# A change to a kernel

A Trainium2 kernel in raw Bass. Each change is traced through the code before it is run; then its result is given, and at the end why.

## The inputs

From the reference program:

~~~python
D_MODEL = 1024
BATCH = 1
SEQ = 2048
DEPTH = 2
DEC_BATCH = 8
DEC_SEQ = 4
PAST_LEN = 1024
PAGE_SIZE = 128
N_A_LAYERS = DEPTH // 2
N_B_LAYERS = DEPTH - N_A_LAYERS
D_A = 2 * D_MODEL
POOL_WINDOWS = (2, 4, 8, 16)
N_POOL_GROUPS = len(POOL_WINDOWS)
G_A = D_A // N_POOL_GROUPS
POOL_BUF = max(POOL_WINDOWS) - 1
N_HEADS = 8
HEAD_DIM = D_MODEL // N_HEADS // 2
KD = 2 * HEAD_DIM
VD = 2 * HEAD_DIM
D_B = N_HEADS * VD
Q_BLOCK = 128
SCALE = HEAD_DIM ** -0.5
EPS = 1e-6
kernel_name = 'yoco_pool_diffattn_decode_step'
_drawn_inputs = setup_inputs
def setup_inputs(seed: int = 0) -> dict:
    key = jax.random.key(seed)
    ks = jax.random.split(key, 32)
    n_pages = PAST_LEN // PAGE_SIZE
    n_used = DEC_BATCH * n_pages
    n_pool = (n_used * 5) // 4
    nrm = jax.random.normal
    f32 = jnp.float32
    page_table = jax.random.permutation(ks[0], n_pool)[:n_used].astype(jnp.int32).reshape(DEC_BATCH, n_pages)
    return {
        'x_prompt': nrm(ks[1], (BATCH, SEQ, D_MODEL), f32),
        'x_sample': nrm(ks[2], (DEC_BATCH, DEC_SEQ, D_MODEL), f32),
        'cache_k': nrm(ks[3], (n_pool, PAGE_SIZE, N_HEADS, KD), f32),
        'cache_v': nrm(ks[4], (n_pool, PAGE_SIZE, N_HEADS, VD), f32),
        'state_pool': nrm(ks[5], (N_A_LAYERS, DEC_BATCH, POOL_BUF, D_A), f32),
        'page_table': page_table,
        'norm_a_g': 1.0 + 0.02 * nrm(ks[6], (N_A_LAYERS, D_MODEL), f32),
        'w_in_a': nrm(ks[7], (N_A_LAYERS, D_MODEL, 2 * D_A), f32) * D_MODEL ** -0.5,
        'w_map_a': nrm(ks[8], (N_A_LAYERS, N_POOL_GROUPS, G_A, G_A), f32) * G_A ** -0.5,
        'scale_a': 1.0 + 0.02 * nrm(ks[9], (N_A_LAYERS, D_A), f32),
        'w_out_a': nrm(ks[10], (N_A_LAYERS, D_A, D_MODEL), f32) * D_A ** -0.5,
        'norm_kv_g': 1.0 + 0.02 * nrm(ks[11], (D_MODEL,), f32),
        'w_kv': nrm(ks[12], (D_MODEL, N_HEADS * (KD + VD)), f32) * D_MODEL ** -0.5,
        'norm_b_g': 1.0 + 0.02 * nrm(ks[13], (N_B_LAYERS, D_MODEL), f32),
        'w_in_b': nrm(ks[14], (N_B_LAYERS, D_MODEL, 2 * D_B), f32) * D_MODEL ** -0.5,
        'lambda_q1': 0.1 * nrm(ks[15], (N_B_LAYERS, HEAD_DIM), f32),
        'lambda_k1': 0.1 * nrm(ks[16], (N_B_LAYERS, HEAD_DIM), f32),
        'lambda_q2': 0.1 * nrm(ks[17], (N_B_LAYERS, HEAD_DIM), f32),
        'lambda_k2': 0.1 * nrm(ks[18], (N_B_LAYERS, HEAD_DIM), f32),
        'subln_g': 1.0 + 0.02 * nrm(ks[19], (N_B_LAYERS, VD), f32),
        'w_out_b': nrm(ks[20], (N_B_LAYERS, D_B, D_MODEL), f32) * D_B ** -0.5,
        'norm_f_g': 1.0 + 0.02 * nrm(ks[21], (D_MODEL,), f32),
    }
def setup_inputs(seed=0):
    import zlib
    import numpy as np
    out = dict(_drawn_inputs(seed))
    spreads = {}
    factors = {'norm_a_g': 2.753,
     'scale_a': 5.222,
     'norm_kv_g': 2.834,
     'norm_b_g': 5.712,
     'lambda_q1': 2.794,
     'lambda_k1': 3.835,
     'lambda_q2': 2.983,
     'lambda_k2': 6.024,
     'subln_g': 8.0,
     'norm_f_g': 2.721}
    for name, (base, spread) in spreads.items():
        noise = np.random.default_rng([zlib.crc32(name.encode()), seed]).standard_normal(out[name].shape)
        drawn = base * np.exp(spread * noise) if base else spread * noise
        out[name] = __import__('jax').numpy.asarray(drawn.astype(out[name].dtype))
    for name, factor in factors.items():
        out[name] = (out[name] * factor).astype(out[name].dtype)
    return out
~~~

## The kernel

This version passes the check below. Parts that the changes do not touch are left out, as marked.

~~~python
import math
from contextlib import ExitStack
import numpy as np
import concourse.bass as bass
from concourse import mybir
ALU = mybir.AluOpType
ACT = mybir.ActivationFunctionType
F32 = mybir.dt.float32
F32R = mybir.dt.float32r
I32 = mybir.dt.int32
AX_X = mybir.AxisListType.X
ds = bass.ds
P = 128
EPS = 1e-6
class Chain:
    def __init__(self, engine, sem, base, steps=None):
        self.engine, self.sem, self.base, self.n, self.steps = engine, sem, base, 0, steps
# ... lines 18 to 27 left out
class Memory:
    def __init__(self, nc, ctx, part):
        self.nc, self.ctx, self.part, self.sems = nc, ctx, part, []
    def sb(self, name, shape, dt=F32):
        return self.ctx.enter_context(self.nc.sbuf_tensor(f"{self.part}_{name}", shape, dt))
    def ps(self, name, shape, dt=F32):
        return self.ctx.enter_context(self.nc.psum_tensor(f"{self.part}_{name}", shape, dt))
    def sem(self, name):
        s = self.ctx.enter_context(self.nc.semaphore(f"{self.part}_{name}"))
        self.sems.append(s)
        return s
# ... lines 39 to 52 left out
FIRST = max(WINDOWS)
WROW = len(DOUBLINGS) + 1 + FIRST
def setup(nc, D, K):
    NFB = K["stateT"].shape[1]
    rows = D["state_pool"].shape[1] * D["state_pool"].shape[2]
    with ExitStack() as ctx:
# ... lines 59 to 61 left out
        state_in, made, turned, taken, scale_in = (m.sem(n) for n in ("state_in", "made", "turned", "taken", "scale_in"))
# ... lines 63 to 70 left out
        def _(pool):
            ident, win = K["ident"], K["win"]
# ... lines 73 to 102 left out
def prep(nc, part, blocks, ident, xh, xl, gain, width):
    NB, KC = len(blocks), width // P
    with ExitStack() as ctx:
# ... lines 106 to 112 left out
        g_in, summed, stat, rooted, scaled, turned, hi, lo = (
# ... lines 114 to 169 left out
FREE = 1
# ... lines 171 to 179 left out
def pool_layer(nc, half, D, K, xh, xl, T, prompt, t0, carry_in, carry_out):
    KC = xh.shape[1]
    w_in, w_map = D["w_in_a"][0], D["w_map_a"][0]
    DA = w_in.shape[1] // 2
    NG = w_map.shape[0]
# ... lines 185 to 187 left out
    NB = D["state_pool"].shape[1]
    TS = sample // NB if sample else 0
    NCH = -(-T // 512)
    CW = T // NCH
    SEG = HIST + prompt + 1
    EW = SEG + (NB * (HIST + TS) if sample else 0)
    with ExitStack() as ctx:
# ... lines 195 to 203 left out
        first = m.sb("first", [P, FIRST])
# ... lines 205 to 214 left out
        def src(kind, g):
# ... lines 216 to 219 left out
        def _(sp):
            def load(kind, g):
                sp.dma_start(wst[kind][:, :, :], src(kind, g)).then_inc(w_in_sem[kind], 16)
            def store(g, j):
                sp.wait_ge(taken_dve, FREE + g * GC + j + 1)
                sp.dma_start(D["gatedT"][ds(g * GA + j * P, P), t0:t0 + T], gated[j % 2][:, :]
                             ).then_inc(out_sem[j % 2], 16)
# ... lines 227 to 251 left out
        def _(act):
# ... lines 253 to 259 left out
            def take(g, i):
# ... lines 261 to 283 left out
                new = a[:, full, rest:CW]
# ... lines 285 to 306 left out
        def _(dve):
# ... lines 308 to 345 left out
            def group(g, last):
                c = Chain(dve, seq, g * STEPS, STEPS)
                dve.wait_ge(pooled, FREE + g * GC)
# ... lines 349 to 359 left out
            dve.sem_inc(pooled, FREE)
            dve.sem_inc(taken_dve, FREE)
# ... lines 362 to 366 left out
        def _(pe):
            pe.sem_inc(mm, FREE)
            with pe.Fori(0, NG) as g:
                for i, (kind, j) in enumerate(UNITS):
                    pe.wait_ge(lo, g * NU + i + 1)
                    if kind == "m" and j == 0:
                        pe.wait_ge(pooled, FREE + g * GC + GC)
                    before = (i - 2) % NU
                    if UNITS[before][0] == "m":
                        pe.wait_ge(taken_dve, FREE + g * GC + (BY_DVE[before] if i >= 2 else 0))
                    else:
                        pe.wait_ge(taken_act, FREE + g * 2 * GC + (BY_ACT[before] if i >= 2 else 0))
# ... lines 379 to 385 left out
def tails(nc, D, K, new):
    NFB = K["tails"].shape[1]
    rows = HIST + new
    NB, TS = D["pool_sample"].shape[1], new // D["pool_sample"].shape[1]
    with ExitStack() as ctx:
# ... lines 391 to 393 left out
        turned, taken, out = m.sem("turned"), m.sem("taken"), m.sem("out")
        block = m.block()
        @block.tensor
        def _(pe):
            for q in range(NFB // 4):
                if q >= 2:
                    pe.wait_ge(taken, q - 1)
                for j in range(4):
                    x = pe.transpose(pt[q % 2][0:rows, j, :], K["tails"][:, 4 * q + j, :], K["ident"][:, :])
                x.then_inc(turned, 1)
        @block.vector
        def _(dve):
            for q in range(NFB // 4):
                dve.wait_ge(turned, q + 1)
                dve.tensor_copy(t[:, 4 * q * P:4 * (q + 1) * P].rearrange("r (j n) -> r j n", j=4),
                                pt[q % 2][0:rows, :, :]).then_inc(taken, 1)
        @block.sync
        def _(sp):
            n = 1
            sp.dma_start(D["pool_sample"][0, :, 0:HIST - TS, :], D["state_pool"][0, :, TS:HIST, :]).then_inc(out, 16)
            sp.wait_ge(taken, NFB // 4)
            sp.dma_start(D["pool_prompt"][0, 0], t[0:HIST, :]).then_inc(out, 16)
            for b in range(NB):
                sp.dma_start(D["pool_sample"][0, b, HIST - TS:HIST, :], t[HIST + TS * b:HIST + TS * (b + 1), :]).then_inc(out, 16)
            sp.wait_ge(out, 16 * (2 + NB))
def out_layer(nc, D, full, rest, rows_x):
    w = D["w_out_a"][0]
    KC, N = w.shape[0] // P, w.shape[1]
    LK = 2
    with ExitStack() as ctx:
# ... lines 424 to 431 left out
        w_sem, g_sem, x_sem, out_sem = ([m.sem(f"{n}{i}") for i in range(2)] for n in ("w_in", "g_in", "x_in", "out"))
        w_hi, w_lo, g_hi, g_lo, mm, added = (m.sem(n) for n in ("whi", "wlo", "ghi", "glo", "mm", "added"))
# ... lines 434 to 438 left out
        def _(sp):
            def load_g(b, s, n):
                sp.dma_start(gst[s][:, :, 0:n], gv[:, :, ds(b * P, n)]).then_inc(g_sem[s], 16)
            def load_x(b, s, n):
                src = D["x_prompt"][0, ds(b * P, n), :] if n == P else rows_x
                sp.dma_start(xs[s][0:n, :], src).then_inc(x_sem[s], 16)
# ... lines 445 to 452 left out
            def step(i, s, n):
                sp.wait_ge(added, 2 * i + s + 1)
                dst = D["x1"][ds((2 * i + s) * P, P), :]
                sp.dma_start(dst, xs[s][:, :]).then_inc(out_sem[s], 16)
                if n:
                    sp.wait_ge(g_lo, 2 * i + s + 1)
                    load_g(2 * i + s + 2, s, n)
                    sp.wait_ge(out_sem[s], 16 * i + 16)
                    load_x(2 * i + s + 2, s, n)
# ... lines 462 to 471 left out
        def _(act):
            def split(i, s, n):
# ... lines 474 to 476 left out
                act.activation(gh[s][:, :, 0:n], gst[s][:, :, 0:n], ACT.Copy).then_inc(g_hi, 1)
            for i in range(KC // LK):
                act.wait_ge(w_sem[i % 2], 16 * (i // 2) + 16)
                act.activation(wh[:, i * LK:(i + 1) * LK, :], wst[i % 2][:, :, :], ACT.Copy).then_inc(w_hi, 1)
# ... lines 481 to 487 left out
        def _(dve):
# ... lines 489 to 491 left out
            def add(i, s, n):
                dve.wait_ge(mm, 2 * i + s + 1)
                dve.wait_ge(x_sem[s], 16 * i + 16)
                dve.tensor_tensor(xs[s][0:n, :], acc[s][0:n, :], xs[s][0:n, :], ALU.add).then_inc(added, 1)
# ... lines 496 to 511 left out
        def _(pe):
            pe.wait_ge(w_lo, KC // LK)
            def product(i, s, n, waits=True):
# ... lines 515 to 517 left out
                for k in range(KC):
                    for c in range(N // 512):
                        cols = slice(c * 512, (c + 1) * 512)
# ... lines 521 to 529 left out
def project(nc, half, D, xh, xl, T, prompt, t0, gains):
    KC = xh.shape[1]
    full, rest = prompt // P, T - prompt
    NB = full + (1 if rest else 0)
    CN = 512
    kinds = [("k", D["w_kv"], 0, 0), ("v", D["w_kv"], 1, 0), ("q", D["w_in_b"][0], 0, 1), ("z", D["w_in_b"][0], 1, 1)]
    W = D["w_kv"].shape[1] // 2
    NI = W // CN
    units = [(i, kd) for i in range(NI) for kd in kinds]
    with ExitStack() as ctx:
# ... lines 540 to 543 left out
        NS = 5
        res = [m.sb(f"res{i}", [P, CN]) for i in range(NS)]
        acc = [m.ps(f"acc{i}", [P, CN]) for i in range(NS)]
        w_sem = [m.sem(f"w_in{i}") for i in range(2)]
        taken = [m.sem(f"taken{i}") for i in range(NS)]
        out_sem = [m.sem(f"out{i}") for i in range(NS)]
        hi, lo, mm = m.sem("hi"), m.sem("lo"), m.sem("mm")
# ... lines 551 to 553 left out
        HD = D["lambda_q1"].shape[1]
        dup = [m.sb(f"twice{i}", [P, 2 * CN]) for i in range(2)]
        dup_out = [m.sem(f"twice_out{i}") for i in range(2)]
        doubled = m.sem("doubled")
# ... lines 558 to 568 left out
        def dest(kd, i, b):
            name, cols = kd[0], slice(i * CN, (i + 1) * CN)
# ... lines 571 to 574 left out
        def _(sp):
            def load(u):
                i, kd = units[u]
                src = kd[1].rearrange("(k p) n -> p k n", p=P)[:, :, kd[2] * W + i * CN:kd[2] * W + (i + 1) * CN]
                sp.dma_start(wst[u % 2][:, :, :], src).then_inc(w_sem[u % 2], 16)
            load(0)
            for u, (i, kd) in enumerate(units):
# ... lines 582 to 585 left out
                for b in range(NB):
                    s, nth, n = slot[b]
                    _, _, d, stored = plan[u, b]
                    if stored:
                        sp.wait_ge(taken[s], FREE + u * per[s] + nth + 1)
# ... lines 591 to 601 left out
        def _(pool):
            for u, (i, kd) in enumerate(units):
                for b in range(NB):
# ... lines 605 to 608 left out
                    pool.wait_ge(taken[s], FREE + u * per[s] + nth + 1)
# ... lines 610 to 624 left out
        def _(act):
            def split(u):
# ... lines 627 to 630 left out
                for k in range(KC):
                    act.activation(wh[u % 2][:, k, :], wst[u % 2][:, k, :], ACT.Copy, scale=gain[:, k:k + 1]).then_inc(hi, 1)
            split(0)
            for u, (i, kd) in enumerate(units):
                if u + 1 < len(units):
                    split(u + 1)
                if kd[0] == "z":
                    for b in range(NB):
                        s, n = take(act, u, b)
                        act.activation(res[s][0:n, :], acc[s][0:n, :], ACT.Silu).then_inc(taken[s], 1)
        @block.vector
        def _(dve):
# ... lines 643 to 649 left out
            for u, (i, kd) in enumerate(units):
                if u + 1 < len(units):
                    split(u + 1)
                if kd[0] != "z":
                    for b in range(NB):
                        s, n = take(dve, u, b)
                        dve.tensor_copy(res[s][0:n, :], acc[s][0:n, :]).then_inc(taken[s], 1)
        @block.tensor
        def _(pe):
            for t in taken:
                pe.sem_inc(t, FREE)
            with pe.Fori(0, NI) as i:
                for j in range(len(kinds)):
                    u = i * len(kinds) + j
                    pe.wait_ge(lo, u * KC + KC)
                    for b in range(NB):
                        s, nth, n = slot[b]
                        pe.wait_ge(taken[s], FREE + u * per[s] + nth)
# ... lines 668 to 671 left out
def load_columns(nc, part, pairs):
    with ExitStack() as ctx:
        m = Memory(nc, ctx, part)
        landed = m.sem("landed")
# ... lines 676 to 682 left out
BIG = -1e30
QUAD = 4
def attention(nc, D, K, S, H, LAG=2):
    NB = S // P
    HD = K["HD"]
    VD = P
    SCALE = float(HD) ** -0.5
    CH = 1024
    NSC = LAG + 1
# ... lines 692 to 699 left out
    with ExitStack() as ctx:
# ... lines 701 to 705 left out
        bias = [m.sb(f"bias{i}", [P, S]) for i in range(2)]
# ... lines 707 to 709 left out
        low = [m.sb(f"lowest{i}", [P, 4]) for i in range(NSC)]
# ... lines 711 to 713 left out
        s_ps = [m.ps(f"s{i}", [P, CH]) for i in range(2)]
        t_ps = [m.ps(f"t{i}", [P, QUAD, P]) for i in range(2)]
        o_ps = m.ps("o", [P, VD])
        x_ps = m.ps("x", [P, 4, P])
        quad_in = [m.sem(f"kq_in{p}") for p in range(2)]
        v_sem = [m.sem(f"v_in{i}") for i in range(2)]
        out_sem = [m.sem(f"o_out{i}") for i in range(2)]
        (scored, reduced, expd, combined, turned, taken, applied, o_done, x_turned, x_hi, x_lo, seq, bias_ok) = (
            m.sem(n) for n in ("scored", "reduced", "expd", "combined", "turned", "taken", "applied", "o_done",
                               "x_turned", "x_hi", "x_lo", "seq", "bias_ok"))
        made, passed, pool_passed = m.sem("made"), m.sem("passed"), m.sem("pool_passed")
# ... lines 725 to 735 left out
        def _(sp):
# ... lines 737 to 746 left out
            for s in out_sem:
                sp.sem_inc(s, 16)
# ... lines 749 to 754 left out
            def head(h, last, a=0):
# ... lines 756 to 758 left out
                for p in range(NQ):
# ... lines 760 to 762 left out
                    sp.wait_ge(o_done, FREE + h * NB + (p + 1) * QUAD)
                    dst = D["o_rows"][p * QUAD * P:(p + 1) * QUAD * P, ds(h * P, P)].rearrange("(b p) n -> p b n", p=P)
                    sp.dma_start(dst, ost[p % 2][:, :, :]).then_inc(out_sem[p % 2], 16)
# ... lines 766 to 769 left out
        def _(pool):
            dist = sc[1][:, 0, :].bitcast(I32)
            slope0 = 2.0 ** (-8.0 / H) / SCALE
            pool.iota(dist, [[1, S]], base=P - S, channel_multiplier=-1).then_inc(made, 1)
            pool.wait_ge(made, 1)
            pool.tensor_scalar(bias[0][:, :], dist, slope0, None, ALU.mult).then_inc(made, 1)
            pool.wait_ge(made, 2)
            pool.affine_select(out=bias[0][:, :], in_=bias[0][:, :], compare_op=ALU.is_ge, fill=BIG, base=S - P,
                               pattern=[[-1, S]], channel_multiplier=1).then_inc(bias_ok, 1)
            def head(h, last, a=0):
# ... lines 780 to 782 left out
                pool.wait_ge(reduced, 2 + h * NCHK)
                pool.sem_inc(pool_passed, 1)
                pool.tensor_scalar(bias[1 - a][:, :], bias[a][:, :], 2.0 ** (-8.0 / H), None, ALU.mult).then_inc(bias_ok, 1)
            pairs(pool, head)
        @block.tensor
        def _(pe):
# ... lines 789 to 799 left out
            def score(h, a, qb, which):
                if qb == 0 and 0 in which:
                    pe.wait_ge(x_lo, h * NB + NB)
                for x in which:
                    c, k0, n = chunks[qb][x]
                    idx = first_chunk[qb] + x
                    out = s_ps[idx % 2]
                    pe.wait_ge(reduced, 2 + h * NCHK + idx - 1)
                    qc = hi[a][:, 2 + c, qb * P:(qb + 1) * P]
                    for o in range(0, n, 512):
                        w = min(512, n - o)
                        keys = slice(k0 + o, k0 + o + w)
                        pe.matmul(out[:, o:o + w], qc, hi[a][:, c, keys], start=True, stop=False)
                        last = pe.matmul(out[:, o:o + w], qc, kl[a][:, c, keys], start=False, stop=True)
                    last.then_inc(scored, 1)
            def turn(h, a, qb, g):
                idx = first_group[qb] + g
                if g == 0:
                    pe.wait_ge(combined, h * NB + qb + 1)
                pe.wait_ge(taken, 2 + h * NGRP + idx - 1)
                for kb in range(g * QUAD, min((g + 1) * QUAD, qb + 1)):
                    last = pe.transpose(t_ps[idx % 2][:, kb % QUAD, :], sc[(a * NB + qb) % NSC][:, 0, kb * P:(kb + 1) * P],
                                        K["ident"][:, :])
                last.then_inc(turned, 1)
            def apply(h, a, qb, g):
                idx = first_group[qb] + g
                pe.wait_ge(taken, 2 + h * NGRP + idx + 1)
                if g == 0:
                    pe.wait_ge(o_done, FREE + h * NB + qb)
                    if qb == 0:
                        pe.wait_ge(v_sem[a], 8 * (h - a) + 16)
                for kb in range(g * QUAD, min((g + 1) * QUAD, qb + 1)):
                    last = pe.matmul(o_ps[:, :], at[idx % 4][:, kb % QUAD, :], v[a][:, kb, :], start=kb == 0, stop=kb == qb)
                last.then_inc(applied, 1)
            def out_groups(h, a, qb, gs):
                gs = list(gs)
# ... lines 836 to 841 left out
            pe.sem_inc(taken, 2)
            pe.sem_inc(reduced, 2)
            pe.sem_inc(o_done, FREE)
# ... lines 845 to 847 left out
            def head(h, last, a=0):
                for qb in range(NB):
                    nx = len(chunks[qb])
                    score(h, a, qb, range(nx // 2))
# ... lines 852 to 857 left out
                    score(h, a, qb, range(nx // 2, nx))
# ... lines 859 to 867 left out
        def _(act):
            act.sem_inc(applied, QUAD)
            def exp(h, a, qb, c):
# ... lines 871 to 873 left out
                act.wait_ge(reduced, 2 + h * NCHK + first_chunk[qb] + last + 1)
                col = 2 * ((n - 1) // CH) + c
                act.activation(sc[s][:, c, 0:n], sc[s][:, c, 0:n], ACT.Exp, scale=-1.0, bias=low[s][:, col:col + 1],
                               accum_out=sums[s][:, c:c + 1]).then_inc(expd, 1)
            def take(h, a, qb, gs):
                for g in gs:
                    idx = first_group[qb] + g
                    n = min(QUAD, qb + 1 - g * QUAD)
                    act.wait_ge(turned, h * NGRP + idx + 1)
                    act.wait_ge(applied, QUAD + h * NGRP + idx - 3)
                    act.activation(at[idx % 4][:, 0:n, :], t_ps[idx % 2][:, 0:n, :], ACT.Copy).then_inc(taken, 1)
            def result(h, a, qb):
# ... lines 886 to 889 left out
                act.activation(ost[q % 2][:, qb % QUAD, :], o_ps[:, :], ACT.Copy,
                               scale=inv[(a * NB + qb) % NSC][:, 0:1]).then_inc(o_done, 1)
            def turned_kq(h, kb, s):
                act.wait_ge(x_turned, h * NB + kb + 1)
                act.activation(hi[s][:, :, kb * P:(kb + 1) * P], x_ps[:, :, :], ACT.Copy).then_inc(x_hi, 1)
# ... lines 895 to 919 left out
        def _(dve):
            def reduce(h, a, qb, which):
                s = (a * NB + qb) % NSC
                for x in which:
                    c, k0, n = chunks[qb][x]
                    idx = first_chunk[qb] + x
                    if x == 0 and not (a == 0 and qb < NSC):
                        b, q = divmod(a * NB + qb - NSC, NB)
                        dve.wait_ge(turned, (h - a + b) * NGRP + first_group[q + 1])
                    if qb == 0 and x == 0:
                        dve.wait_ge(bias_ok, h + 1)
                    ch = k0 // CH
                    if ch:
                        dve.wait_ge(reduced, 2 + h * NCHK + idx)
                    b0 = S - (qb + 1) * P + k0
                    dve.wait_ge(scored, h * NCHK + idx + 1)
                    dve.sem_inc(passed, 1)
                    dve.tensor_tensor_reduce(sc[s][:, c, k0:k0 + n], s_ps[idx % 2][:, 0:n], bias[a][:, b0:b0 + n], -SCALE,
                                             low[s][:, 2 * ch - 2 + c:2 * ch - 1 + c] if ch else -BIG, ALU.add, ALU.min,
                                             low[s][:, 2 * ch + c:2 * ch + c + 1]).then_inc(reduced, 1)
            def combine(h, a, qb):
# ... lines 941 to 944 left out
                if not (a == 0 and qb < NSC):
                    b, q = divmod(a * NB + qb - NSC, NB)
                    dve.wait_ge(o_done, FREE + (h - a + b) * NB + q + 1)
# ... lines 948 to 952 left out
                dve.scalar_tensor_tensor(out=sc[s][:, 0, 0:n], in0=sc[s][:, 1, 0:n], scalar=coef[s][:, 0:1],
                                         in1=sc[s][:, 0, 0:n], op0=ALU.mult, op1=ALU.add).then_inc(combined, 1)
            def split_kq(h, kb, s):
                blk = slice(kb * P, (kb + 1) * P)
# ... lines 957 to 963 left out
            def head(h, last, a=0):
                for qb in range(NB):
                    nx = len(chunks[qb])
                    back = state.pop(0) if state else None
                    reduce(h, a, qb, range(nx // 2))
# ... lines 969 to 972 left out
                    reduce(h, a, qb, range(nx // 2, nx))
# ... lines 974 to 980 left out
def constants_b(nc, D, K):
    HD = D["lambda_q1"].shape[1]
    K["HD"] = HD
    with ExitStack() as ctx:
# ... lines 985 to 988 left out
        v_in, seq, exped = m.sem("v_in"), m.sem("seq"), m.sem("exped")
# ... lines 990 to 997 left out
        def _(dve):
            dve.wait_ge(v_in, 80)
            for j in range(2):
                dve.tensor_tensor_reduce(junk[:, :], vec[2 * j][:, :], vec[2 * j + 1][:, :], 1.0, 0.0, ALU.mult, ALU.add,
                                         dot[:, j:j + 1]).then_inc(seq, 1)
                dve.wait_ge(seq, j + 1)
            dve.tensor_scalar(K["gain_v"][:, :], K["gain_v"][:, :], 1.0 - LAMBDA_INIT, None, ALU.mult)
            dve.wait_ge(exped, 1)
            dve.tensor_tensor(K["neglam"][:, :], ex[:, 1:2], ex[:, 0:1], ALU.subtract).then_inc(seq, 1)
            dve.wait_ge(seq, 3)
            dve.tensor_scalar(K["neglam"][:, :], K["neglam"][:, :], -LAMBDA_INIT, None, ALU.add)
        @block.scalar
        def _(act):
            act.wait_ge(seq, 2)
            act.activation(ex[:, :], dot[:, :], ACT.Exp).then_inc(exped, 1)
def sample_attention(nc, D, K, S, H, NB, TS):
    HD = K["HD"]
    R = NB * TS
    HR = H * TS
    ROWS = 2 * HR
    NPG, PG = D["page_table"].shape[1], D["cache_k"].shape[1]
    assert PG == P
    PAST = NPG * PG
    KEYS = PAST + TS
    SCALE = float(HD) ** -0.5
    GP = 4
    NG = NPG // GP
    HH = H // 2
    with ExitStack() as ctx:
        m = Memory(nc, ctx, "smp")
        table = m.sb("table", [1, NB * NPG], I32)
        qrow, krow = m.sb("q_rows", [R, H * P]), m.sb("k_rows", [R, H * P])
        vnew = m.sb("v_new", [TS, H * P])
        qT, kn = m.sb("qT", [P, H, R]), m.sb("k_newT", [P, H, R])
        qd = m.sb("q_diag", [P, H * (ROWS + TS)])
        kp, vp = m.sb("k_page", [P, NPG, H * P]), m.sb("v_page", [P, NPG, H * P])
        kT = [m.sb(f"kT{i}", [P, H, GP * P]) for i in range(NG)]
        bias, pr = m.sb("bias", [ROWS, KEYS]), m.sb("probs", [ROWS, KEYS])
        low = m.sb("lowest", [ROWS, NG + 1])
# ... lines 1037 to 1052 stand in the diff
        (made, seq, r_turned, r_taken, q_ready, turned, scored, reduced, expd, mixed, a_turned, a_taken, applied,
         o_taken, passed) = (m.sem(n) for n in (
             "made", "seq", "r_turned", "r_taken", "q_ready", "turned", "scored", "reduced", "expd", "mixed",
             "a_turned", "a_taken", "applied", "o_taken", "passed"))
        block = m.block()
        tab_src = D["page_table"].rearrange("(o b) g -> o (b g)", o=1)
        def load_page(eng, tab, cache, b, g, dst, sem):
            n = eng.value_load(tab[0:1, ds(b * NPG + g, 1)], min_val=0, max_val=cache.shape[0] - 1)
# ... lines 1061 to 1069 stand in the diff
            sp.wait_ge(tab_in, 16)
            def load_k(b, first=False):
                for g in range(NPG):
                    if not first:
                        sp.wait_ge(turned, (b - 1) * 2 * NPG + 2 * g + 2)
                    load_page(sp, table, D["cache_k"], b, g, kp, k_in)
            def load_v(b, first=False):
                if not first:
                    sp.wait_ge(applied, b)
                for g in range(NPG):
                    load_page(sp, table, D["cache_v"], b, g, vp, v_in)
                sp.dma_start(vnew[:, :], D["v_sample"][ds(b * TS, TS), :]).then_inc(vn_in, 16)
            load_k(0, True)
            load_k(1)
            load_v(0, True)
# ... lines 1085 to 1095 stand in the diff
            rv = rows[:, :].rearrange("r (c h t) -> r c h t", c=2, h=H)
            for h in range(H):
                x = pool.memset(rv[:, :, h, :], 2.0 ** (-8.0 * (h + 1) / H) / SCALE)
            x.then_inc(made, 1)
            ti = ints[:, 0:ROWS].rearrange("r (c t) -> r c t", t=TS)
            pool.iota(ti, [[0, 2 * H], [1, TS]], base=0, channel_multiplier=0).then_inc(made, 1)
            pool.wait_ge(made, 3)
            pool.tensor_copy(rowt[:, :], ints[:, 0:ROWS]).then_inc(made, 1)
            pool.wait_ge(made, 4)
            pool.iota(ints[:, :], [[1, KEYS]], base=-PAST, channel_multiplier=0).then_inc(made, 1)
            pool.wait_ge(made, 5)
            pool.tensor_copy(bias[:, :], ints[:, :]).then_inc(made, 1)
        @block.vector
        def _(dve):
            c = Chain(dve, seq, 0)
            ident = K["ident"]
            dve.sem_inc(taken[1], FREE)
            dve.sem_inc(reduced, FREE)
            dve.wait_ge(made, 6)
            for row, col in ((rowt, tcol), (rows, scol)):
                c.link(dve.tensor_tensor_reduce(row[:, :], row[:, :], ident[0:ROWS, 0:ROWS], 1.0, 0.0, ALU.mult, ALU.add,
                                                col[:, :]))
            c.link(dve.tensor_scalar(bias[:, :], bias[:, :], tcol[:, 0:1], scol[:, 0:1], ALU.subtract, ALU.mult))
            c.link(dve.tensor_scalar(mask[:, :], bias[:, PAST:KEYS], 0.0, BIG, ALU.is_gt, ALU.mult))
            c.link(dve.tensor_tensor(bias[:, PAST:KEYS], bias[:, PAST:KEYS], mask[:, :], ALU.add))
            c.link(dve.tensor_copy(sel[0:HR, :], ident[0:HR, 0:HR]))
            c.link(dve.tensor_copy(sel[HR:ROWS, :], ident[HR:ROWS, HR:ROWS]))
            c.link(dve.memset(lamc[:, :], 1.0))
            c.link(dve.tensor_copy(lamc[HR:ROWS, :], K["neglam"][HR:ROWS, :]))
            SEQ0 = c.n
# ... lines 1126 to 1133 stand in the diff
                    dve.wait_ge(scored, b * (NG + 1))
                for comp in range(2):
                    part = slice(comp * HD, (comp + 1) * HD)
# ... lines 1137 to 1159 stand in the diff
                dve.reciprocal(rsum[:, :], ssum[:, :]).then_inc(seq, 1)
                dve.wait_ge(seq, k + 1)
# ... lines 1162 to 1186 stand in the diff
                act.activation(pr[:, :], pr[:, :], ACT.Exp, scale=-1.0, bias=low[:, NG:NG + 1], accum_out=ssum[:, :]
# ... lines 1188 to 1195 stand in the diff
                pages(b, False)
# ... lines 1197 to 1202 stand in the diff
            pe.sem_inc(o_taken, FREE)
            pe.wait_ge(row_in, 32)
            for j in range(4):
                src = qrow if j < 2 else krow
                if j >= 2:
# ... lines 1208 to 1267 stand in the diff
    pairs = full // 2
    with ExitStack() as ctx:
        m = Memory(nc, ctx, "last")
        wst = [m.sb(f"wst{i}", [P, 2, N]) for i in range(2)]
        wh, wl = m.sb("w_hi", [P, KC, N], F32R), m.sb("w_lo", [P, KC, N], F32R)
        gf = m.sb("gain_f", [P, N])
        o, z, x1, sq, y = ([m.sb(f"{n}{i}", [P, N]) for i in range(2)] for n in ("o", "z", "x1", "sq", "y"))
        gh = [m.sb(f"g_hi{i}", [P, KC, P], F32R) for i in range(2)]
        gl = [m.sb(f"g_lo{i}", [P, KC, P], F32R) for i in range(2)]
        hs, hr, hq = ([m.sb(f"{n}{i}", [P, H]) for i in range(2)] for n in ("head_sum", "head_root", "head_r"))
        ys, yr, yq = ([m.sb(f"{n}{i}", [P, 1]) for i in range(2)] for n in ("row_sum", "row_root", "row_r"))
        t_ps = [m.ps(f"t{i}", [P, KC, P]) for i in range(2)]
        acc = [m.ps(f"acc{i}", [P, N]) for i in range(2)]
        w_sem, oz_sem, x_sem, out_sem = ([m.sem(f"{n}{i}") for i in range(2)] for n in ("w_in", "oz_in", "x1_in", "out"))
        (gf_in, whi, wlo, gated_z, squared, h_mean, h_root, seq, gated, turned, g_hi, g_lo, mm, added, y_sq, y_mean, y_root,
         recip, done) = (m.sem(n) for n in (
             "gf_in", "whi", "wlo", "gated_z", "squared", "h_mean", "h_root", "seq", "gated", "turned", "ghi", "glo", "mm",
             "added", "y_sq", "y_mean", "y_root", "recip", "done"))
        block = m.block()
        wv = w.rearrange("(k p) n -> p k n", p=P)
        def run(eng, pre, post):
            def pair(b, after=P):
                pre(b + 1, 1, P)
                post(b, 0, P)
                pre(b + 2, 0, after)
                post(b + 1, 1, P)
            pre(0, 0, P)
            pair(0)
            with eng.Fori(1, pairs - 1) as i:
                pair(2 * i)
            pair(full - 2, rest)
            post(full, 0, rest)
        @block.sync
        def _(sp):
            sp.dma_start(gf[:, :], D["norm_f_g"].partition_broadcast(P)).then_inc(gf_in, 16)
            def store(b, s, n):
                sp.wait_ge(done, b + 1)
                dst = D["y_rows"][ds(b * P, P), :] if n == P else D["ys_rows"]
                sp.dma_start(dst, y[s][0:n, :]).then_inc(out_sem[s], 16)
            def pre(b, s, n):
                if not (isinstance(b, int) and b < 2):
                    sp.wait_ge(turned, b - 1)
                for src, t in ((D["o_rows"], o), (D["z_rows"], z)):
                    sp.dma_start(t[s][0:n, :], src[ds(b * P, n), :]).then_inc(oz_sem[s], 16)
                if not (isinstance(b, int) and b < 2):
                    store(b - 2, s, P)
                sp.dma_start(x1[s][0:n, :], D["x1"][ds(b * P, n), :]).then_inc(x_sem[s], 16)
# ... lines 1315 to 1324 left out
            store(full - 1, 1, P)
            store(full, 0, rest)
# ... lines 1327 to 1335 left out
        def _(act):
            for k in range(KC):
                act.wait_ge(w_sem[(k // 2) % 2], 16 * (k // 4) + 16)
                act.activation(wh[:, k, :], wst[(k // 2) % 2][:, k % 2, :], ACT.Copy, scale=K["gain_v"][:, 0:1]).then_inc(whi, 1)
            def pre(b, s, n):
# ... lines 1341 to 1346 left out
                act.wait_ge(turned, b + 1)
                if not (isinstance(b, int) and b < 2):
                    act.wait_ge(mm, b - 1)
                act.activation(gh[s][:, :, 0:n], t_ps[s][:, :, 0:n], ACT.Copy).then_inc(g_hi, 1)
# ... lines 1351 to 1357 left out
        def _(dve):
# ... lines 1359 to 1363 left out
            def pre(b, s, n):
# ... lines 1365 to 1367 left out
                dve.tensor_reduce(hs[s][0:n, :], heads(sq[s]), AX_X, ALU.add).then_inc(seq, 1)
                dve.wait_ge(seq, k + 1)
                dve.tensor_scalar(hs[s][0:n, :], hs[s][0:n, :], float(H) / N, EPS, ALU.mult, ALU.add).then_inc(h_mean, 1)
# ... lines 1371 to 1377 left out
                dve.tensor_tensor(gl[s][:, :, 0:n], t_ps[s][:, :, 0:n], f32(gh[s][:, :, 0:n]), ALU.subtract).then_inc(g_lo, 1)
            def post(b, s, n):
                dve.wait_ge(mm, b + 1)
                dve.wait_ge(x_sem[s], 8 * (b - s) + 16)
                dve.tensor_tensor(x1[s][0:n, :], acc[s][0:n, :], x1[s][0:n, :], ALU.add).then_inc(added, 1)
                dve.wait_ge(y_sq, b + 1)
                dve.tensor_scalar(ys[s][0:n, :], ys[s][0:n, :], 1.0 / N, EPS, ALU.mult, ALU.add).then_inc(y_mean, 1)
# ... lines 1385 to 1393 left out
        def _(pe):
            ident = K["ident"]
            def pre(b, s, n):
# ... lines 1397 to 1399 left out
                for k in range(KC):
                    x = pe.transpose(t_ps[s][:, k, 0:n], o[s][0:n, k * P:(k + 1) * P], ident[0:n, 0:n])
                x.then_inc(turned, 1)
            def post(b, s, n):
# ... lines 1404 to 1408 left out
                for k in range(KC):
                    for c in range(N // 512):
                        cols = slice(c * 512, (c + 1) * 512)
                        last = three(pe, acc[s][0:n, cols], gh[s][:, k, 0:n], gl[s][:, k, 0:n],
                                     wh[:, k, cols], wl[:, k, cols], k == 0, k == KC - 1)
                last.then_inc(mm, 1)
            run(pe, pre, post)
def program(nc, D):
    S, DM = D["x_prompt"].shape[1:]
    NB, TS = D["x_sample"].shape[:2]
    R = NB * TS
    NT = S + R
    DA = D["w_in_a"].shape[2] // 2
    half = S // 2
    KC = DM // P
    D["gatedT"] = nc.dram_tensor("gatedT", (DA, NT), F32, kind="Internal").ap()
    for n in ("x1", "q_rows", "z_rows", "o_rows"):
        D[n] = nc.dram_tensor(n, (NT, DM), F32, kind="Internal").ap()
    for n in ("k_twice", "q_twice"):
        D[n] = nc.dram_tensor(n, (S, 2 * DM), F32, kind="Internal").ap()
# ... lines 1429 to 1434 left out
    with ExitStack() as ctx:
        m = Memory(nc, ctx, "all")
        K = {"ident": m.sb("ident", [P, P])}
        with ExitStack() as front:
# ... lines 1439 to 1443 left out
            K["tails"] = f.sb("tails", [P, DA // P, HIST + R])
            setup(nc, D, K)
            for h, T in enumerate((half, half + R)):
                with ExitStack() as part:
# ... lines 1448 to 1451 left out
                    if h:
                        blocks.append((x_sample, R))
                    prep(nc, f"prepa{h}", blocks, K["ident"], xh, xl, D["norm_a_g"][0], DM)
# ... lines 1455 to 1470 left out
        H = D["cache_k"].shape[2]
# ... lines 1472 to 1479 left out
def kernel(**inputs):
# ... lines 1481 to 1483 left out
    arrays, D = {}, {}
# ... lines 1485 to 1487 left out
        D[name] = nc.dram_tensor(f"in_{name}", a.shape, mybir.dt.from_np(a.dtype), kind="ExternalInput").ap()
    (B, S, DM), (DB, TS, _) = inputs["x_prompt"].shape, inputs["x_sample"].shape
    _, page, H, KD = inputs["cache_k"].shape
    VD = inputs["cache_v"].shape[3]
# ... lines 1492 to 1498 left out
    for name, shape in outs.items():
        D[name] = nc.dram_tensor(f"out_{name}", shape, F32, kind="ExternalOutput").ap()
# ... lines 1501 to 1503 left out
~~~

## The check

Each version is built for the chip and then run in the instruction-level simulator with its race detector on. The run must end, and the outputs must be finite and agree with the reference within bounds. A version can fail by a data race, a semaphore race, a deadlock, NaN or inf, wrong values, a read of memory that it has not written, or a refusal by the build. The simulator fills memory that was never written with NaN and refuses most reads of bytes that still belong to an earlier tile.

## Change 1, to the kernel above

~~~diff
--- before.py
+++ after.py
@@ -1037,16 +1037,17 @@
         ssum, rsum, coef, lamc, tcol, scol = (m.sb(n, [ROWS, 1]) for n in ("sum", "rsum", "coef", "lamc", "t_col", "s_col"))
         sel, mc = m.sb("sel", [ROWS, HR]), m.sb("mix", [ROWS, HR])
         aT = m.sb("aT", [P, (NPG + 1) * HR])
-        o = m.sb("o", [TS, H * P])
+        oT = m.sb("oT", [P, H, R])
+        o = m.sb("o", [R, H * P])
         ints = m.sb("ints", [ROWS, KEYS], I32)
         rowt, rows = m.sb("row_t", [ROWS, ROWS]), m.sb("row_s", [ROWS, ROWS])
         mask = m.sb("mask", [ROWS, TS])
-        t_ps = [m.ps(f"t{i}", [P, HH, P]) for i in range(2)]
+        t_ps = [[m.ps(f"t{i}{s}", [P, HH, P]) for s in range(2)] for i in range(2)]
         s_ps = [m.ps(f"s{i}", [ROWS, GP * P]) for i in range(NG)]
-        n_ps = m.ps("new", [ROWS, TS])
         a_ps = m.ps("a", [P, (NPG + 1) * HR])
-        o_ps = m.ps("o_ps", [TS, H * P])
-        row_in, tab_in, vn_in, o_out = (m.sem(n) for n in ("row_in", "tab_in", "vn_in", "o_out"))
+        on_ps = m.ps("o_new", [P, HR + TS])
+        n_ps = on_ps[0:ROWS, HR:HR + TS]
+        row_in, tab_in, vn_in, o_out, o_back, o_copied = (m.sem(n) for n in ("row_in", "tab_in", "vn_in", "o_out", "o_back", "o_copied"))
         k_in = [m.sem(f"k_in{i}") for i in range(NPG)]
         v_in = [m.sem(f"v_in{i}") for i in range(NPG)]
         taken = [m.sem(f"taken{i}") for i in range(2)]
@@ -1061,9 +1062,6 @@
             eng.dma_start(dst[:, g, :], cache[ds(n, 1), :, :, :].rearrange("o p h d -> (o p) (h d)")).then_inc(sem[g], 16)
         @block.sync
         def _(sp):
-            def store(b):
-                sp.wait_ge(o_taken, FREE + b + 1)
-                sp.dma_start(D["o_rows"][ds(S + b * TS, TS), :], o[:, :]).then_inc(o_out, 16)
             sp.dma_start(table[:, :], tab_src).then_inc(tab_in, 16)
             sp.dma_start(qrow[:, :], D["q_rows"][S:S + R, :]).then_inc(row_in, 16)
             sp.dma_start(krow[:, :], D["k_sample"]).then_inc(row_in, 16)
@@ -1085,11 +1083,10 @@
             with sp.Fori(2, NB) as b:
                 load_k(b)
                 load_v(b - 1)
-                store(b - 2)
             load_v(NB - 1)
-            store(NB - 2)
-            store(NB - 1)
-            sp.wait_ge(o_out, 16 + 16 * NB)
+            sp.wait_ge(o_copied, 2)
+            sp.dma_start(D["o_rows"][S:S + R, :], o[:, :]).then_inc(o_out, 16)
+            sp.wait_ge(o_out, 16)
         @block.gpsimd
         def _(pool):
             pool.memset(qd[:, :], 0.0).then_inc(made, 1)
@@ -1126,8 +1123,8 @@
             for j in range(4):
                 dst = qT if j < 2 else kn
                 dve.wait_ge(r_turned, j + 1)
-                dve.tensor_copy(dst[:, (j % 2) * HH:(j % 2 + 1) * HH, :], t_ps[j % 2][:, :, 0:R]).then_inc(r_taken, 1)
-            def pages(b, first):
+                dve.tensor_copy(dst[:, (j % 2) * HH:(j % 2 + 1) * HH, :], t_ps[j % 2][0][:, :, 0:R]).then_inc(r_taken, 1)
+            def diagonal(b, first):
                 if first:
                     dve.wait_ge(r_taken, 4)
                 else:
@@ -1137,23 +1134,25 @@
                     diag = qd[part, :].rearrange("p (h x) -> p h x", h=H)[:, :, comp * HR:comp * HR + TS]
                     x = dve.tensor_copy(diag, qT[part, :, ds(b * TS, TS)])
                     x.then_inc(q_ready, 1)
-                for g in range(NPG):
+            def pages(b, gs):
+                for g in gs:
                     dve.wait_ge(turned, b * 2 * NPG + 2 * g + 2)
-                    dve.tensor_copy(kT[g // GP][:, HH:H, (g % GP) * P:(g % GP + 1) * P], t_ps[1][:, :, :]).then_inc(taken[1], 1)
+                    dve.tensor_copy(kT[g // GP][:, HH:H, (g % GP) * P:(g % GP + 1) * P], t_ps[1][g % 2][:, :, :]
+                                    ).then_inc(taken[1], 1)
             def take_a(b):
                 dve.wait_ge(a_turned, b + 1)
                 dve.tensor_copy(aT[:, 0:NPG * HR], a_ps[:, 0:NPG * HR])
                 dve.tensor_copy(aT[0:TS, NPG * HR:], a_ps[0:TS, NPG * HR:]).then_inc(a_taken, 1)
-            def reduce(b):
-                for g in range(NG + 1):
-                    ps = s_ps[g][:, :] if g < NG else n_ps[:, :]
-                    cols = slice(g * GP * P, (g + 1) * GP * P) if g < NG else slice(PAST, KEYS)
-                    if g:
-                        dve.wait_ge(reduced, FREE + b * (NG + 1) + g)
-                    dve.wait_ge(scored, b * (NG + 1) + g + 1)
-                    dve.sem_inc(passed, 1)
-                    dve.tensor_tensor_reduce(pr[:, cols], ps, bias[:, cols], -SCALE, low[:, g - 1:g] if g else -BIG,
-                                             ALU.add, ALU.min, low[:, g:g + 1]).then_inc(reduced, 1)
+            def reduce(b, place):
+                n = {NG - 1: None, NG: NG - 1}.get(place, place)
+                ps = n_ps if n is None else s_ps[n][:, :]
+                cols = slice(PAST, KEYS) if n is None else slice(n * GP * P, (n + 1) * GP * P)
+                if place:
+                    dve.wait_ge(reduced, FREE + b * (NG + 1) + place)
+                dve.wait_ge(scored, b * (NG + 1) + place + 1)
+                dve.sem_inc(passed, 1)
+                dve.tensor_tensor_reduce(pr[:, cols], ps, bias[:, cols], -SCALE, low[:, place - 1:place] if place else -BIG,
+                                         ALU.add, ALU.min, low[:, place:place + 1]).then_inc(reduced, 1)
             def weigh(b):
                 dve.wait_ge(expd, b + 1)
                 k = SEQ0 + 2 * b
@@ -1162,25 +1161,33 @@
                 dve.tensor_tensor(coef[:, :], rsum[:, :], lamc[:, :], ALU.mult).then_inc(seq, 1)
                 dve.wait_ge(seq, k + 2)
                 dve.tensor_scalar(mc[:, :], sel[:, :], coef[:, 0:1], None, ALU.mult).then_inc(mixed, 1)
-            pages(0, True)
-            reduce(0)
-            weigh(0)
+            diagonal(0, True)
+            pages(0, range(NPG))
+            for place in range(NG + 1):
+                reduce(0, place)
             with dve.Fori(1, NB) as b:
-                pages(b, False)
+                diagonal(b, False)
+                pages(b, range(GP))
+                weigh(b - 1)
+                pages(b, range(GP, NPG))
+                for place in range(NG):
+                    reduce(b, place)
                 take_a(b - 1)
-                reduce(b)
-                weigh(b)
+                reduce(b, NG)
+            weigh(NB - 1)
             take_a(NB - 1)
+            dve.wait_ge(o_back, 2)
+            dve.tensor_copy(o[:, HH * P:].rearrange("r (h v) -> r h v", h=HH), t_ps[1][0][0:R, :, :]).then_inc(o_copied, 1)
         @block.scalar
         def _(act):
             act.sem_inc(taken[0], FREE)
-            act.sem_inc(o_out, 16)
             def pages(b, first):
                 for g in range(NPG):
                     act.wait_ge(turned, b * 2 * NPG + 2 * g + 1)
                     if g % GP == 0 and not first:
-                        act.wait_ge(scored, (b - 1) * (NG + 1) + g // GP + 1)
-                    act.activation(kT[g // GP][:, 0:HH, (g % GP) * P:(g % GP + 1) * P], t_ps[0][:, :, :], ACT.Copy
+                        n = g // GP
+                        act.wait_ge(scored, (b - 1) * (NG + 1) + (n + 2 if n == NG - 1 else n + 1))
+                    act.activation(kT[g // GP][:, 0:HH, (g % GP) * P:(g % GP + 1) * P], t_ps[0][g % 2][:, :, :], ACT.Copy
                                    ).then_inc(taken[0], 1)
             def exp(b):
                 act.wait_ge(reduced, FREE + b * (NG + 1) + NG + 1)
@@ -1188,8 +1195,8 @@
                                ).then_inc(expd, 1)
             def result(b):
                 act.wait_ge(applied, b + 1)
-                act.wait_ge(o_out, 16 + 16 * b)
-                act.activation(o[:, :], o_ps[:, :], ACT.Copy).then_inc(o_taken, 1)
+                act.activation(oT[:, :, ds(b * TS, TS)], on_ps[:, 0:HR].rearrange("p (h t) -> p h t", h=H), ACT.Copy
+                               ).then_inc(o_taken, 1)
             pages(0, True)
             exp(0)
             with act.Fori(1, NB) as b:
@@ -1197,6 +1204,9 @@
                 exp(b)
                 result(b - 1)
             result(NB - 1)
+            act.wait_ge(o_back, 1)
+            act.activation(o[:, 0:HH * P].rearrange("r (h v) -> r h v", h=HH), t_ps[0][0][0:R, :, :], ACT.Copy
+                           ).then_inc(o_copied, 1)
         @block.tensor
         def _(pe):
             ident = K["ident"]
@@ -1208,60 +1218,80 @@
                     pe.wait_ge(r_taken, j - 1)
                 for h in range(HH):
                     hh = (j % 2) * HH + h
-                    x = pe.transpose(t_ps[j % 2][:, h, 0:R], src[:, hh * P:(hh + 1) * P], ident[0:R, 0:R])
+                    x = pe.transpose(t_ps[j % 2][0][:, h, 0:R], src[:, hh * P:(hh + 1) * P], ident[0:R, 0:R])
                 x.then_inc(r_turned, 1)
             pe.wait_ge(r_taken, 4)
             def q_of(h):
                 return qd[:, h * ROWS:(h + 1) * ROWS]
-            def score(b, first):
-                for g in range(NPG):
-                    pe.wait_ge(k_in[g], 16 * b + 16)
-                    for j in range(2):
-                        if not (first and g == 0):
-                            pe.wait_ge(taken[j], FREE + b * NPG + g)
-                        for h in range(HH):
-                            hh = j * HH + h
-                            x = pe.transpose(t_ps[j][:, h, :], kp[:, g, hh * P:(hh + 1) * P], ident[:, :])
-                        x.then_inc(turned, 1)
-                    if g % GP == GP - 1:
-                        n = g // GP
-                        for j in range(2):
-                            pe.wait_ge(taken[j], FREE + b * NPG + g + 1)
-                        if n == 0:
-                            pe.wait_ge(q_ready, 2 * b + 2)
-                        if not first:
-                            pe.wait_ge(reduced, FREE + (b - 1) * (NG + 1) + n + 1)
-                        for h in range(H):
-                            x = pe.matmul(s_ps[n][:, :], q_of(h), kT[n][:, h, :], start=h == 0, stop=h == H - 1)
-                        x.then_inc(scored, 1)
+            def turn(b, g, first):
+                pe.wait_ge(k_in[g], 16 * b + 16)
+                for j in range(2):
+                    if not (first and g < 2):
+                        pe.wait_ge(taken[j], FREE + b * NPG + g - 1)
+                    for h in range(HH):
+                        hh = j * HH + h
+                        x = pe.transpose(t_ps[j][g % 2][:, h, :], kp[:, g, hh * P:(hh + 1) * P], ident[:, :])
+                    x.then_inc(turned, 1)
+            def score(b, n, first):
+                for j in range(2):
+                    pe.wait_ge(taken[j], FREE + b * NPG + (n + 1) * GP)
+                if n == 0:
+                    pe.wait_ge(q_ready, 2 * b + 2)
                 if not first:
-                    pe.wait_ge(reduced, FREE + b * (NG + 1))
+                    place = n + 1 if n == NG - 1 else n
+                    pe.wait_ge(reduced, FREE + (b - 1) * (NG + 1) + place + 1)
                 for h in range(H):
-                    x = pe.matmul(n_ps[:, :], q_of(h), kn[:, h, ds(b * TS, TS)], start=h == 0, stop=h == H - 1)
+                    x = pe.matmul(s_ps[n][:, :], q_of(h), kT[n][:, h, :], start=h == 0, stop=h == H - 1)
                 x.then_inc(scored, 1)
-            def apply(b):
+            def score_new(b, first):
+                if not first:
+                    pe.wait_ge(reduced, FREE + (b - 1) * (NG + 1) + NG)
+                    pe.wait_ge(o_taken, FREE + b - 1)
+                for h in range(H):
+                    x = pe.matmul(n_ps, q_of(h), kn[:, h, ds(b * TS, TS)], start=h == 0, stop=h == H - 1)
+                x.then_inc(scored, 1)
+            def turn_a(b):
                 pe.wait_ge(mixed, b + 1)
                 for g in range(NPG + 1):
                     n = P if g < NPG else TS
                     x = pe.matmul(a_ps[0:n, g * HR:(g + 1) * HR], pr[:, g * P:g * P + n], mc[:, :], start=True, stop=True)
                 x.then_inc(a_turned, 1)
+            def apply(b, last=False):
                 for g in range(NPG):
                     pe.wait_ge(v_in[g], 16 * b + 16)
                 pe.wait_ge(vn_in, 16 * b + 16)
                 pe.wait_ge(a_taken, b + 1)
                 pe.wait_ge(o_taken, FREE + b)
+                if not last:
+                    pe.wait_ge(reduced, FREE + (b + 1) * (NG + 1) + NG)
                 for h in range(H):
                     for g in range(NPG + 1):
                         n = P if g < NPG else TS
                         v = vp[:, g, h * P:(h + 1) * P] if g < NPG else vnew[:, h * P:(h + 1) * P]
-                        x = pe.matmul(o_ps[:, h * P:(h + 1) * P], aT[0:n, g * HR + h * TS:g * HR + (h + 1) * TS], v,
+                        x = pe.matmul(on_ps[:, h * TS:(h + 1) * TS], v, aT[0:n, g * HR + h * TS:g * HR + (h + 1) * TS],
                                       start=g == 0, stop=g == NPG)
                 x.then_inc(applied, 1)
-            score(0, True)
+            def step(b, first):
+                for g in range(NPG):
+                    turn(b, g, first)
+                    if g % GP == 0 and g:
+                        score(b, g // GP - 1, first)
+                score_new(b, first)
+                if not first:
+                    turn_a(b - 1)
+                score(b, NG - 1, first)
+                if not first:
+                    apply(b - 1)
+            step(0, True)
             with pe.Fori(1, NB) as b:
-                score(b, False)
-                apply(b - 1)
-            apply(NB - 1)
+                step(b, False)
+            turn_a(NB - 1)
+            apply(NB - 1, True)
+            pe.wait_ge(o_taken, FREE + NB)
+            for h in range(H):
+                x = pe.transpose(t_ps[h // HH][0][0:R, h % HH, :], oT[:, h, :], ident[:, :])
+                if h % HH == HH - 1:
+                    x.then_inc(o_back, 1)
 def last_layer(nc, D, K, full, rest, H):
     w = D["w_out_b"][0]
     KC, N = w.shape[0] // P, w.shape[1]
~~~

### Trace

1. Hunks in order.
 - Buffers: adds `oT` [P,8,32], and `o` grows to R=32 partitions. `t_ps` goes from two to four tensors, `n_ps` becomes columns 32:36 of `on_ps`, `o_ps` goes, and `o_back` and `o_copied` are new.
 - Sync queue: the per-`b` `store` and its `o_taken` wait go, replaced by one store at the end.
 - Vector: `pages` splits into `diagonal` and `pages(b, gs)`. `reduce` is called per place. The loop is reordered: `weigh(b - 1)`, two `reduce` calls, `take_a(b - 1)`, last `reduce`.
 - Scalar: `pages` gets new `scored` counts, `result` writes `oT`, and a final copy to `o` is added.
 - Tensor: `score`/`apply` become `turn`, `score`, `score_new`, `turn_a`, `apply`, `step`, with final transposes.

2. Constants: NB=8, TS=4, R=32, H=8, HR=32, ROWS=64, NPG=8, GP=4, NG=2, HH=4, KEYS=1028, FREE=1. There are three places per `b`.

3. PSUM space. Each `t_ps` is 4*128*4 = 2048 B, so four banks. The two `s_ps` take two, `a_ps` 288*4 = 1152 B takes one, `on_ps` 36*4 = 144 B takes one. That is eight banks of eight. SBUF grows by 1 KiB for `oT`; `o` costs 4096 B per partition as before. Space fits.

4. Do the `t_ps` slots rotate safely? `turn(b, g)` waits `FREE + b * NPG + g - 1`. Slot g%2 was last used by turn number 8b+g-2, whose copy brings `taken[j]` to FREE+8b+g-1. For b=0, g=0 and 1 skip the wait; slot 0's earlier reads are closed by `pe.wait_ge(r_taken, 4)`, and slot 1 was unused. b=1, g=0 waits for FREE+7, the copy of turn 6. Correct.

5. Does place order match? PE increments `scored` in the order s_ps[0], n_ps, s_ps[1]. `reduce` maps place 0 to s_ps[0], place 1 to n_ps, place 2 to s_ps[1], so counts 3b+1, 3b+2 and 3b+3 agree. In Scalar's `pages`, g=4 waits 3(b-1)+3, which is s_ps[1] of b-1. Vector's half of kT is guarded because `reduce(b-1, 2)` already waited for that count.

6. Bank sharing in `on_ps`. `score_new(b)` and `apply(b-1)` are closed groups run one after the other, so the Trainium skill's PSUM page warning about a `first_mm` clearing another open group's bits does not bite: bits are cleared, not data. For collisions: `apply(b-1)` waits `reduced` FREE+3b+2, so Vector has finished n_ps of b. `score_new(b)` waits `o_taken` FREE+b-1, so Scalar finished `result(b-2)`. `result(b-1)` waits `applied` b. Every pair is ordered, and the last `apply(7, True)` needs no wait since `apply(6)` in step 7 already waited for place 1 of b=7.

7. The single buffer `pr` is next, since the loop on Vector was reordered. Its accesses: `reduce` writes `pr[:, cols]`; Scalar's `exp` rewrites `pr[:, :]`; PE's `turn_a` reads `pr[:, g * P:g * P + n]` for g=0..8. It is allocated once, `m.sb("probs", [ROWS, KEYS])`, with no second copy.

8. Old order: `take_a(b - 1)` waited `a_turned` >= b before `reduce(b)`, so every read of the b-1 probabilities was done before Vector overwrote them. New order in the loop: `for place in range(NG): reduce(b, place)` and only then `take_a(b - 1)`. Is that removed wait replaced by another?

9. Trip b=1. PE's `step(1, False)` issues turns 0..4, `score(1, 0)`, turns 5..7, `score_new(1)`, then `turn_a(0)`, then `score(1, 1)`, then `apply(0)`. `turn_a(0)` waits only `mixed` >= 1 and reads pr of b=0.
 Vector does `diagonal(1)`, pages 0..3, `weigh(0)` (`mixed` becomes 1), pages 4..7 (last wait `turned` >= 32), then `reduce(1, 0)`. Its waits are `scored` >= 4, met by `score(1, 0)`, and the printed ones on turns. All those PE instructions precede `turn_a(0)` in PE order. `reduce(1, 0)` then writes `pr[:, 0:512]`, which `turn_a(0)` reads for g=0..3.

10. Could the opposite order hold instead, with `turn_a(0)` required to finish first or to follow? `reduce(1, 0)` waits on nothing that `turn_a(0)` or any later PE instruction increments. In the other direction, `turn_a(0)` follows `score_new(1)`, whose waits are `reduced` >= FREE+2 and `o_taken` >= FREE; neither is an increment of b=1's reduces. So neither direction is ordered.
 `reduce(1, 1)` writes `pr[:, 1024:1028]` after `scored` >= 5, from `score_new(1)`, which is still just before `turn_a(0)`; its g=8 matmul reads those four columns. The same holds on each trip 1..7. Engines run their own streams and meet only through semaphores, as the Trainium skill's architecture page states.

11. Does `weigh` placement or `exp` add ordering? `weigh(0)` precedes the reduce but only releases `turn_a(0)`; it does not wait for it. `exp(1)` waits place 2, which comes after `take_a(0)`, so that write is safe. Only places 0 and 1 are exposed.

12. Remaining places. No wait cycle appears: `take_a(b-1)` needs `turn_a(b-1)`, which needs only `weigh(b-1)` and `score_new(b)`; `apply(b-1)` then needs `a_taken` b. `load_v` and `load_k` waits keep their counts. Overwriting aT by `take_a(b)` needs `a_turned` b+1, after `apply(b-1)` in PE's in-order completion.

13. The end: PE waits `o_taken` FREE+8, and t_ps[0][0] and t_ps[1][0] were last copied under counts that `score(7, 1)` waited for. Transposes of `oT[:, h, :]` [128,32] give [32,128]; Scalar and Vector copy disjoint halves of `o`, each after its `o_back`, and the store waits `o_copied` 2. All 32 columns of `oT` are written by eight `result` calls of four.

14. Weighing: the one fault is the unordered pair `reduce(b, 0)`/`reduce(b, 1)` writing `pr` against `turn_a(b-1)` reading it, present on every schedule because no semaphore links them. If it went unreported, values would be wrong too, but the race should be met first. The forecast is a data race on SBUF `probs`.

Verdict before the run: it fails with a data race (chance of passing: 4 in 100).

### Result

The version failed with a data race.

~~~text
RaceCondition: Single-core race (core 0)
WRITE(smp_probs) without proper synchronization with prior op READ(smp_probs) which is PE instruction #14153, but this WRITE is only synchronized with PE instructions through #14144.
Prior Instruction I-16641 :  PE Matmult wait:S[smp_mixed]>=R[PE_PE___fori_16445_i_snap_16448] out=[dt.float32@smp_a_set:[[288, 128], [1, 32]]] in=[dt.float32@smp_mix_set:[[32, 64], [1, 32]], dt.float32@smp_probs_set:[[1028, 64], [1, 128]]] start_tensor_calc=True stop_tensor_calc=True tile_size=(64, 128) tile_position=(0, 0) 
Current Instruction I-16188 : DVE TENSOR_TENSOR_REDUCE_ADD_MIN out=[dt.float32@smp_probs_set:[[1028, 64], [1, 512]], dt.float32@smp_lowest_set:[[3, 64], [1, 1]]] in=[dt.float32@smp_s0_set:[[512, 64], [1, 512]], dt.float32@smp_bias_set:[[1028, 64], [1, 512]], 1000000000000000000000000000000, -0.125] isa_opcode=174 verify=True op_name=TENSOR_TENSOR_REDUCE_ADD_MIN rd1_en=True subdim=0 shape=CustomDveShape.TTSS imm2=0.0 row=2 perf_max=0 stateful=False 
~~~

## Trying a fix

Trace step 9 found this fault. The DVE write to `smp_probs`, 512 columns from `smp_s0`, is `reduce(b, 0)`; PE read #14153, released by `smp_mixed`, is a `turn_a(b - 1)` matmul, while the write is synchronized with PE only through #14144. The exposed place 1 needs the same cure.

~~~diff
--- before.py
+++ after.py
@@ -1171,8 +1171,7 @@
                 weigh(b - 1)
                 pages(b, range(GP, NPG))
-                for place in range(NG):
+                take_a(b - 1)
+                for place in range(NG + 1):
                     reduce(b, place)
-                take_a(b - 1)
-                reduce(b, NG)
             weigh(NB - 1)
             take_a(NB - 1)
~~~

`take_a(b - 1)` waits `a_turned` for b, so all nine reads of `pr` end before place 0 or 1 is written. The new risk is a wait cycle, but `turn_a(b - 1)` needs only `weigh(b - 1)`, the turns and earlier scores, whose `reduced` counts belong to trip b-1; `apply(b - 1)` comes later on PE. `aT` stays guarded by PE order. A second fault in left-out lines or in the shared `on_ps` bank remains possible, so a pass is likely but not certain. Chance of passing: 88 in 100.

The patched version passed the check.

The run confirms that the earlier `take_a(b - 1)` clears the reported race and that the check meets no wait cycle or second fault; the patched version was not run on a chip. It cures the fault: the `a_turned` wait now precedes every reduce of the trip. It gives up the unsafe overlap of places 0 and 1 with `turn_a(b - 1)`. A bare `a_turned` wait before `reduce(b, 0)`, with `take_a` left late, is untested.

## Why change 1 failed

Engines are ordered only by semaphores, as the Trainium skill's architecture page states. Before the change, `take_a(b - 1)` stood ahead of `reduce(b)`, so the wait written for `a_ps` also protected `pr`. The last `turn_a` matmul raises `a_turned`, and matmuls complete in program order by the skill's tensor engine page, so one count covers all the reads. A chip could multiply the new scores in place of the probabilities they overwrote (not run).

The trace in hindsight. The forecast was right, and by the real cause. Steps 8 to 10 decided it, and they hold: the last `turned` wait of the pages before `reduce(1, 0)` recounts as 16 + 14 + 2 = 32, and its own `scored` wait as 3 + 0 + 1 = 4. Step 14 overstates one point: the pair is unordered, so values would be wrong only where the write came before the read, not in every run.

The failing run settles that place 0 is unordered. Place 1, which step 10 also names (`scored` >= 5, columns 1024:1028), is not in the message; by the code it is equally open, and the patched version closes it with the same `take_a`. The patched version also supports steps 4 to 6, 12 and 13, since it leaves the lines they rest on alone, apart from the place of `take_a`.

To carry over. When a step of a software pipeline is moved on one engine, list the waits inside the moved call and check which buffers each protected. Here a wait meant for `a_ps` was also the only thing keeping `pr` from being overwritten early.
